# A change to a kernel

A Trainium2 kernel in raw Bass. Each change is traced through the code before it is run; then its result is given, and at the end why.

## The inputs

From the reference program:

~~~python
D_MODEL = 2048
BATCH = 1
SEQ = 256
DEPTH = 1
HEAD_DIM = 64
ATTN_HEADS = D_MODEL // 128
KV_HEADS = ATTN_HEADS // 4
Q_DIM = ATTN_HEADS * HEAD_DIM
KV_DIM = KV_HEADS * HEAD_DIM
WINDOW = 128
ATTN_BLOCK = 128
ROPE_THETA = 10000.0
D_INNER = D_MODEL
SSM_HEAD_DIM = 64
SSM_HEADS = D_INNER // SSM_HEAD_DIM
SSM_GROUPS = 4
D_STATE = 128
CONV_WIDTH = 4
CHUNK = 128
CONV_DIM = D_INNER + 2 * SSM_GROUPS * D_STATE
FFN_HIDDEN = -(-(8 * D_MODEL) // (3 * 256)) * 256
PLE_DIM = 256
IN_DIM = Q_DIM + 2 * KV_DIM + D_INNER + CONV_DIM + SSM_HEADS + 2 * D_MODEL
NORM_EPS = 1e-6
SSM_NORM_EPS = 1e-5
ATTN_WIDTH = D_MODEL // 2
N_Q_HEADS = ATTN_WIDTH // HEAD_DIM
N_KV_HEADS = N_Q_HEADS // 4
GQA_GROUP = N_Q_HEADS // N_KV_HEADS
N_BRANCH = 3
CMP_LEN = 32
CMP_STRIDE = 16
CMP_OVERLAP = CMP_LEN // CMP_STRIDE
SLC_LEN = 64
SLC_TOPK = 16
WINDOW_2 = 512
Q_BLOCK = 64
CONV_CHANNELS = D_MODEL - ATTN_WIDTH
CONV_TAPS = 31
D_MIX = ATTN_WIDTH + CONV_CHANNELS
FFN_CONV_TAPS = 3
def setup_inputs(seed=0):
    out = dict(first_inputs(seed))
    for name, value in second_inputs(seed + 1).items():
        if name != "x":
            out[name + "_2"] = value
    return out
def setup_inputs(seed=0):
    import zlib
    import numpy as np
    out = dict(_drawn_inputs(seed))
    spreads = {}
    factors = {'conv_b': 3.386,
     'd_skip': 3.203,
     'sinks': 7.612,
     'g_ple': 6.527,
     'mix_norm_g_2': 5.321,
     'cmp_pos_2': 2.846,
     'conv_b_2': 20.484,
     'conv_ln_g_2': 18.064,
     'conv_ln_b_2': 37.871,
     'ffn_norm_g_2': 3.89,
     'ffn_conv_b_2': 22.066,
     'final_norm_g_2': 22.075}
    for name, (base, spread) in spreads.items():
        noise = np.random.default_rng([zlib.crc32(name.encode()), seed]).standard_normal(out[name].shape)
        drawn = base * np.exp(spread * noise) if base else spread * noise
        out[name] = __import__('jax').numpy.asarray(drawn.astype(out[name].dtype))
    for name, factor in factors.items():
        out[name] = (out[name] * factor).astype(out[name].dtype)
    return out
~~~

## The kernel

This version passes the check below. Parts that the changes do not touch are left out, as marked.

~~~python
from collections import deque
import numpy as np
import concourse.bass as bass
from concourse import mybir
F32 = mybir.dt.float32
F32R = mybir.dt.float32r
I32 = mybir.dt.int32
ALU = mybir.AluOpType
ACT = mybir.ActivationFunctionType
AXX = mybir.AxisListType.X
ADD, SUB, MUL, MAX, MIN = ALU.add, ALU.subtract, ALU.mult, ALU.max, ALU.min
P = 128
T = 256
D = 2048
KD = D // P
FFN = 5632
NEG = -1e30
NSUB = 4
NRAW = 4
NHL = 5
LEAD = 4
HOLD = 2
LATE = 3
FULL_XBC = 7
MATS = ["rot", "rdup0", "rdup1", "triu", "negT", "dup0", "dup1", "anti", "ident", "ones"]
VECS = [("g_mix", 16), ("cw", 96), ("cb", 24), ("g_ssd", 16), ("dsk", 16), ("g_ffn", 16), ("g_ple", 16),
        ("gm2", 16), ("cw2", 248), ("g_fin", 16), ("cb2", 8), ("lng", 8), ("lnb", 8), ("gf2", 16),
        ("fcw", 264), ("fcb", 88), ("gfin2", 16), ("invf", 1)]
VOFF = {}
_o = 0
for _n, _w in VECS:
    VOFF[_n] = (_o, _w)
    _o += _w
NVEC = _o
class Steps:
    def __init__(self, nc, name, *names):
        self.sem = nc.alloc_semaphore(name)
        self.n = len(names) or 1
        self.place = {s: j + 1 for j, s in enumerate(names)}
    def at(self, i, s=None):
        return i * self.n + (self.place[s] if s is not None else self.n)
class Lane:
    def __init__(self, plan):
        self.plan, self.todo, self.live, self.width = plan, deque(), [], 1
    def extend(self, stages):
        self.todo.extend(stages)
    def step(self):
        while self.todo and len(self.live) < self.width:
            if isinstance(self.todo[0], int):
                if self.live:
                    break
                self.width = self.todo.popleft()
            else:
                name, i, phases = self.todo.popleft()
                self.live.append([name, i, deque(phases)])
        for stage in list(self.live):
            name, i, phases = stage
            if phases:
                ph = phases.popleft()
                if ph is not None:
                    self.plan.append((name, i, ph))
            else:
                self.live.remove(stage)
    def drain(self):
        while self.todo or self.live:
            self.step()
    def holds(self, name, i):
        return any(x[:2] == [name, i] for x in self.live) or any(
            not isinstance(x, int) and x[:2] == (name, i) for x in self.todo)
def stage(name, i, n, late=0, gaps=()):
    out = [None] * late
    for ph in range(n):
        out.append(ph)
        if ph in gaps:
            out.append(None)
# ... lines 76 to 85 stand in the diff
def attn2_stage(t, late):
    return stage("attn2", t, 9, late)
def all_units():
    us = []
    add = lambda *p, **k: us.append(Unit(*p, **k))
    order = lambda i: "turn" if i else "joint"
    wide = (0, 1, 2, 3)
    for i in range(4):
        add("w_in", 0, 16, 256 * i, "U1", "ev_q", i, mode=order(i), mid=(("norm", 0, 0),) if i == 0 else (), hold=2 if i == 0 else 0,
            gens=([stage("rotary", 0, 3), stage("biases", 0, 2)] if i == 0 else []) + [stage("rope_q", i, 2)])
    add("w_in", 0, 16, 1024, "U1", "ev_k", 0, mode="turn", gens2=[stage("full_u1", 0, 4)], gens=[stage("rope_k", 0, 2), stage("rope_k", 1, 2)])
    add("w_in", 0, 16, 1280, "U1", "ev_v", 0, nc=288, more=6656, nat=True, mode="nat",
        gens=[2] + [attn1_stage(t, LATE if t == 1 else 0) for t in range(8)] + [1, stage("cums", 0, 2)])
    for i in range(12):
        add("w_in", 0, 16, 3584 + 256 * i, "U1", "ev_xbc", i, mode="full" if i < FULL_XBC else "turn",
            gens2=[stage("conv4", i, 3)] + ([stage("dt", 0, 2)] if i == 0 else []))
    for i in range(8):
        add("w_in", 0, 16, 6688 + 256 * i, "U1", "ev_ga", i, mode="turn", before=("all",) if i == 0 else (),
            gens=[stage("ssd", g, 6) for g in range(4)] if i == 0 else (), pace=2)
        add("w_attn_br", 0, 8, 256 * i, "AT", "ev_oa", i, mode="turn", pace=2)
    for i in range(8):
        add("w_in", 0, 16, 1536 + 256 * i, "U1", "ev_z", i, mode="turn", banks=wide,
            before=("side",) if i == 0 else ())
    for i in range(8):
        add("w_in", 0, 16, 8736 + 256 * i, "U1", "ev_gs", i, mode="turn", banks=wide, mid=(("norm", 1, 0),) if i == 0 else (),
            hold=HOLD if i == 0 else 0)
    for i in range(8):
        add("w_ssd_br", 0, 16, 256 * i, "YH", "ev_os", i, mode=order(i), banks=wide)
    for i in range(8):
        add("w_o", 0, 16, 256 * i, "MH", "ev_h", i, mode=order(i), banks=wide)
    for half in range(2):
        for i in range(11):
            first = half == 0 and i == 0
            add("w_gate", 0, 16, 256 * (11 * half + i), "F1", "ev_g1", 11 * half + i, banks=wide, mode=order(11 * half + i),
                mid=(("norm", 2, 0),) if first else (), hold=HOLD if first else 0)
            add("w_up", 0, 16, 256 * (11 * half + i), "F1", "ev_u1", 11 * half + i, banks=wide, mode="turn")
        for i in range(8):
            if half and i == 3:
                us[-2].mid = (("load_p", 0, 0),)
# ... lines 125 to 131 stand in the diff
    def ca_cg(i, mode="full", mid=(), **k):
        add("w_in_2", 0, 16, 2608 + 256 * i, "U2", "ev_ca", i, mode=mode, mid=mid[:1] if i else mid, **k)
        add("w_in_2", 0, 16, 3632 + 256 * i, "U2", "ev_cg", i, mode=mode, banks=k.get("banks", (0, 1, 2)),
            mid=(("load_w1", 0, 0),) if i == 0 else (), gens=[stage("full_u2", 0, 4)] if i == 0 else [],
            gens2=[stage("conv31", i, 11)] + ([stage("ln", 0, 7)] if i == 3 else []))
    def k2(br):
        add("w_in_2", 0, 16, 1536 + 512 * br, "U2", "ev_k2", br, mode="full", before=("side",),
            gens=[stage("dup_k2", br, 2)] + ([stage("turn_bias", 0, 4)] if br else []))
    def q2(i, **k):
        add("w_in_2", 0, 16, 256 * i, "U2", "ev_q2", i, mode="full", gens2=[stage("scc", 0, 1), stage("scc", 1, 1)] if i == 0 else [],
            gens=[attn2_stage(2 * i, 0), attn2_stage(2 * i + 1, 2 if i == 0 else 0)], banks=(0, 1), **k)
    ca_cg(0, "one", (("load_pos", 0, 0), ("join", 0, 0)), hold=HOLD)
    add("w_in_2", 0, 16, 1024, "U2", "ev_cmp", 0, mode="full", mid=(("load_w1", 1, 0),),
        gens=[stage("compress", 0, 3, 1)])
    add("w_in_2", 0, 16, 1280, "U2", "ev_cmp", 1, mode="full", mid=(("load_bias", 0, 0),),
        gens=[stage("compress", 1, 3, 1)])
    ca_cg(1)
    k2(0)
    k2(1)
    ca_cg(2)
    add("w_in_2", 0, 16, 1792, "U2", "ev_v2", 0, nat=True)
    add("w_in_2", 0, 16, 1792 + 512, "U2", "ev_v2", 1, nc=304, nat=True, mode="nat")
    q2(0, before=("side", 2))
    ca_cg(3, banks=(0, 1))
    q2(1)
    q2(2)
    q2(3)
    for i in range(8):
        add("w_out_2", 1024, 8, 256 * i, "MXC", "ev_add", i, banks=(0, 1), before=("conv",) if i == 0 else ())
    for i in range(8):
        add("w_out_2", 0, 8, 256 * i, "MXA", "ev_h", 24 + i, mode="turn", banks=wide, before=("side",) if i == 0 else ())
    for half in range(2):
# ... lines 164 to 169 stand in the diff
            add("w_down_2", 2816 * half, 22, 256 * i, "G2", "ev_h" if not half else "ev_fin",
                32 + i if not half else i, banks=wide, k0=22 * half, mode=order(i))
    return us
def pieces(us):
    subs, gb, joins = [], 0, 0
    for n, u in enumerate(us):
        if u.mode not in ("one", "full") and len(u.banks) % 2 == 0:
            gb += gb % 2
        b = u.banks[gb % len(u.banks)]
        gb += 1
        u.bank, u.turn = b, (0, 1)
        if u.mode not in ("one", "full"):
            b2 = u.banks[gb % len(u.banks)]
            gb += 1
            u.turn = (0, 1) if b < b2 else (1, 0)
            u.pair = (min(b, b2), max(b, b2))
            u.bank = None
            u.join = None
            if u.mode != "nat" and u.ev not in ("ev_h", "ev_fin"):
                u.join = joins
                joins += 1
        for ms in (((u.turn[0],), (u.turn[1],)) if u.mode == "turn" else ((0, 1),)):
            step = NSUB * 256 // (u.nc if len(ms) == 2 else P)
            subs += [(n, ms, k, min(step, u.nk - k)) for k in range(0, u.nk, step)]
    return subs
def weight_places(us, subs):
    at, size = [], {}
    for n, ms, k, c in subs:
        u = us[n]
        at.append(size.get(u.w, 0))
        size[u.w] = at[-1] + P * c * (u.nc if len(ms) == 2 else P)
    return at, size
def make_plan(us):
    plan = []
    subs = pieces(us)
    side, conv = Lane(plan), Lane(plan)
    for s in range(NRAW):
        plan.append(("fetch", s, 0))
    nf, ns = NRAW, 0
    for s in range(4):
        plan.append(("seed", s, 0))
        plan.append(("split", s, 0))
        ns += 1
    full = {s for s, x in enumerate(subs) if us[x[0]].mode == "full"}
    side.extend([stage("sum_x", 0, 4)])
    def side_step():
        mark = len(plan)
        side.step()
        new = plan[mark:]
        if any(x[0] == "attn2" and x[2] == 8 and x[1] >= 4 for x in new):
            del plan[mark:]
            for x in new:
                if x[0] == "attn2" and x[2] == 8 and x[1] >= 4:
                    while conv.holds("conv31", x[1] // 2):
                        conv.step()
                plan.append(x)
    held, later = [], []
    for s, (n, ms, k, c) in enumerate(subs):
        u = us[n]
        while nf < len(subs) and nf - NRAW < ns:
            plan.append(("fetch", nf, 0))
            nf += 1
        while ns < len(subs) and ns <= s + LEAD:
            if ns not in full:
                plan.append(("split", ns, 0))
            ns += 1
            if nf < len(subs) and nf - NRAW < ns:
                plan.append(("fetch", nf, 0))
                nf += 1
        if k == 0 and (len(ms) == 2 or ms[0] == u.turn[0]):
            for what in u.before:
                if what == "all":
                    conv.drain()
                    side.drain()
                elif what == "side":
                    side.drain()
                elif what == "conv":
                    while conv.todo or conv.live:
                        conv.step()
                        side_step()
# ... lines 250 to 252 left out
        if k + c == u.nk and (len(ms) == 2 or ms[0] == u.turn[1]):
            u.end = s + 1
            held.append((s + u.hold, n))
            later.append((s + u.hold, n))
# ... lines 257 to 261 left out
        if (s + 1) % u.pace == 0:
# ... lines 263 to 268 left out
def hybrid_block_kernel(nc, a, out):
    units = all_units()
    plan, subs = make_plan(units)
    w_at, _ = weight_places(units, subs)
# ... lines 273 to 360 left out
    PS = nc.alloc_psum_tensor("PS", [P, 8, 512], F32)
# ... lines 362 to 364 left out
    def mat(n):
        i = MATS.index(n)
        return M9[:, i, :] if i < 8 else M2[:, i - 8, :]
# ... lines 368 to 442 left out
    nrm_pe, nrm_d, nrm_a = steps("norm_sums"), steps("norm_d", "ms", "rn"), steps("norm_root")
# ... lines 444 to 477 left out
    cp_pe, cp_d, cp_a = steps("compress_pe", "w1", "w2"), steps("compress_d", "gt", "g", "half", "c0", "c1"), steps(
# ... lines 479 to 482 left out
    gt_d, gt_a = steps("gate_d", "c0", "c1", "half"), steps("gate_a")
# ... lines 484 to 503 left out
        "gate2_a", "t00", "t01", "th"), steps("up2_d", "z", *[f"t{k}{m}" for k in (1, 2) for m in range(2)], "m")
    u2_a = steps("up2_a", "t00", "t01")
    fin_d, res_d = steps("fin_added", "near", "far"), steps("result")
    EMPTIED = {"ev_h": (h_d, None), "ev_pp": (pp_a, None),
               "ev_ca": (ca_d, None), "ev_cg": (cg_d, "a"), "ev_cmp": (cmp_d, "k"), "ev_k2": (k2_d, None),
               "ev_v2": (v2_a, "c1"), "ev_xbc": (evx_d, None), "ev_q2": (q2_d, None), "ev_add": (add_d, None),
               "ev_fin": (fin_d, None)}
    ends = {(u.ev, u.i): u.end for u in units}
    def end_of(ev, i):
        return ends[ev, i]
    ln_after, attn2_after, odd, lnp = {}, {}, None, None
    for kind, i, ph in plan:
        if kind == "attn2" and i % 2 and ph not in (2, 6, 8):
            odd = (i, ph)
            if lnp is not None:
                attn2_after[odd], lnp = lnp, None
        elif kind == "ln" and ph < 2:
            ln_after[ph], lnp = odd, ph
    BANK7 = {0: (a2_d[1], "mb0"), 1: (a2_d[1], "cb1"), 3: (a2_a[1], "pt0"), 4: (a2_d[1], "mb1"), 5: (a2_a[1], "ptc"),
             7: (a2_a[1], "pt1")}
    LN_READ = {0: "mean", 1: "rs"}
    def sync_program(e):
        for i in (0, 2):
            src = a["xT"][512 * i:512 * (i + 1), :].rearrange("(t p) n -> p t n", p=P)
            e.dma_start(H[:, 4 * i:4 * i + 4, :], src).then_inc(x_in[i], 16)
        for kind, s, _ in plan:
            if kind == "load_w1":
                e.wait_ge(sub_done.sem, end_of("ev_pg", 7))
                e.dma_start(W1[s][:, :, :].rearrange("p l e -> p (l e)"), a["cmp_w1"][s]).then_inc(w1_in[s], 16)
            elif kind == "load_bias":
                e.wait_ge(rows_out, 16)
                e.wait_ge(pg_d.sem, pg_d.at(7, "c"))
                e.dma_start(BM[:, :, :], bass.AP(scratch.tensor, 0, [[1, P], [384, 16], [1, T]])).then_inc(bmr_in, 16)
            if kind != "fetch":
                continue
            w = words(s)
            src = a[units[subs[s][0]].w][w_at[s]:w_at[s] + P * w].rearrange("(p f) -> p f", p=P)
            if s >= NRAW:
                if s - NRAW in split_no:
                    e.wait_ge(split_lo.sem, split_no[s - NRAW] + 1)
                else:
                    e.wait_ge(sub_done.sem, s - NRAW + 1)
            e.dma_start(RAW[s % NRAW][:, 0:w], src).then_inc(raw_in[s % NRAW], 16)
        for i in range(8):
            e.wait_ge(res_d.sem, 2 * i + 2)
            e.dma_start(outv[:, 2 * i:2 * i + 2, :], H[:, 2 * i:2 * i + 2, :]).then_inc(stored, 16)
        e.wait_ge(stored, 8 * 16)
    def pool_program(e):
        for z in Z:
            e.memset(z[:, :, 0:30], 0.0).then_inc(pad.sem)
        def rotary(i, ph):
            if ph == 2:
                e.wait_ge(rot_a.sem, rot_a.at(0, "cos"))
                e.dma_start(OHC[:, :], a["ohc"]).then_inc(ohc_in, 16)
        def biases(i, ph):
            if ph == 1:
                e.wait_ge(bias_d.sem, bias_d.at(0, "rv"))
                e.dma_start(scratch, RV[:, :]).then_inc(rows_out, 16)
        def load_p(i, ph):
            e.wait_ge(sub_done.sem, end_of("ev_u1", 21))
            e.dma_start(PPT[:, :, :], a["pT"].rearrange("(t p) n -> p t n", p=P)).then_inc(p_in, 16)
        def load_pos(i, ph):
            e.wait_ge(sub_done.sem, end_of("ev_h", 23))
            for b in BLK:
                e.memset(b[:, :, :], 0.0).then_inc(blank.sem)
            e.dma_start(PSC[0:64, :, :], a["cmp_posT"]).then_inc(pos_k_in, 16)
            e.dma_start(PSC[64:128, :, :], a["cmp_posT"]).then_inc(pos_v_in, 16)
        def join(i, ph):
            e.dma_start(W2[:, 0:2, :], a["cmp_w2"].rearrange("k d e -> d k e")).then_inc(w2_in, 16)
        def evac(n, _):
            u = units[n]
            if u.ev == "ev_xbc" and u.i == FULL_XBC - 1:
                e.wait_ge(sub_done.sem, u.end)
                for i in range(2):
                    src = a["xT"][1024 * i:1024 * (i + 1), :].rearrange("(t p) n -> p t n", p=P)
                    e.dma_start(H[:, 8 * i:8 * i + 8, :], src).then_inc(x_again, 16)
        todo = dict(rotary=rotary, biases=biases, load_p=load_p, load_pos=load_pos, join=join, evac=evac)
        for kind, i, ph in plan:
            if kind in todo:
                todo[kind](i, ph)
# ... lines 584 to 589 stand in the diff
        def emptied(n):
            u = units[n]
            if u.mode in ("joint", "turn") and u.join is not None:
                e.wait_ge(joined.sem, joined.at(u.join))
            elif u.ev == "ev_v":
                e.wait_ge(dt_d.sem, dt_d.at(0, "x1"))
            else:
                st, step = EMPTIED[u.ev]
                e.wait_ge(st.sem, st.at(u.i, step))
                if u.ev == "ev_v2" and u.i == 1:
                    e.wait_ge(gt_d.sem, gt_d.at(0, "c1"))
        def bank_free(n, b):
            prev = held_bank.get(b)
            held_bank[b] = n
            if prev is None:
                if b in (3, 4):
                    e.wait_ge(ssd_a.sem, ssd_a.at(3, "ec3"))
                return
            emptied(prev)
            if b == 2 and units[n].rhs == "MXA" and b not in after_heads:
                e.wait_ge(A["MXA"].lo_made.sem, 8)
                after_heads.add(b)
        def sub(s, _):
# ... lines 613 to 618 stand in the diff
            new = (u.rhs, u.mode == "full", u.k0, k) not in begun
            begun.add((u.rhs, u.mode == "full", u.k0, k))
            if u.mode == "full":
                e.wait_ge(raw_in[s % NRAW], 16 * (s // NRAW + 1))
                if new:
                    e.wait_ge(full_a[u.rhs].sem, k + c)
                w = RAW[s % NRAW][:, :].rearrange("p (t n) -> p t n", n=256)
                for t in range(c):
                    kt = k + t
                    for m in range(2):
                        tok = mm(PS[:, u.bank, m * T:(m + 1) * T], w[:, t, m * P:(m + 1) * P], H[:, kt, :],
                                 kt == 0 and m == 0, kt == u.nk - 1)
                tok.then_inc(sub_done.sem)
                return
            s = split_no[s]
            e.wait_ge(split_lo.sem, s + 1)
            cols = words(split_list[s]) // c
            hi = WH[s % NHL][:, 0:c * cols].rearrange("p (t n) -> p t n", n=cols)
            lo = WL[s % NHL][:, 0:c * cols].rearrange("p (t n) -> p t n", n=cols)
            for t in range(c):
                kt = k + t
                if new:
                    e.wait_ge(x.lo_made.sem, u.k0 + kt + 1)
                firstk, lastk, fin = kt == 0, kt == u.nk - 1, t == c - 1
                if u.mode == "nat":
                    for bb in range(2):
                        o = PS[:, u.pair[bb], 0:u.nc]
                        xh, xl = x.hi(kt)[:, bb * P:(bb + 1) * P], x.lo(kt)[:, bb * P:(bb + 1) * P]
                        mm(o, xh, hi[:, t, :], firstk, False)
                        mm(o, xl, hi[:, t, :], False, False)
                        tok = mm(o, xh, lo[:, t, :], False, lastk)
                elif u.mode != "one":
                    for j, m in enumerate(ms):
                        o = PS[:, u.pair[m], :]
                        mm(o, hi[:, t, j * P:(j + 1) * P], x.both(kt), firstk, False)
                        tok = mm(o[:, 0:T], lo[:, t, j * P:(j + 1) * P], x.hi(kt), False, lastk)
                elif u.nat:
                    b = u.bank
                    for bb in range(2):
                        o = PS[:, b, bb * u.nc:(bb + 1) * u.nc]
                        xh, xl = x.hi(kt)[:, bb * P:(bb + 1) * P], x.lo(kt)[:, bb * P:(bb + 1) * P]
                        mm(o, xh, hi[:, t, 0:u.nc], firstk and bb == 0, False)
                        mm(o, xl, hi[:, t, 0:u.nc], False, False)
                        tok = mm(o, xh, lo[:, t, 0:u.nc], False, lastk)
                else:
                    for m in range(2):
                        o = PS[:, u.bank, m * T:(m + 1) * T]
                        wh, wl = hi[:, t, m * P:(m + 1) * P], lo[:, t, m * P:(m + 1) * P]
                        mm(o, wh, x.hi(kt), firstk and m == 0, False)
                        mm(o, wh, x.lo(kt), False, False)
                        tok = mm(o, wl, x.hi(kt), False, lastk)
                if fin:
                    tok.then_inc(sub_done.sem)
        def norm(j, _):
            o = PS[:, 7, :]
            if j == 0:
                e.wait_ge(mats_in, 32)
            if j == 1:
                e.wait_ge(cum_d.sem, cum_d.at(0, "dse"))
            elif j == 5:
                e.wait_ge(A["MXA"].lo_made.sem, 8)
            elif j:
                e.wait_ge(nrm_d.sem, nrm_d.at(j - 1, "ms"))
            e.wait_ge(sq_d.sem, 8 * j + 8)
            mm(o[:, 0:T], mat("ones"), SQA[:, 0, :], True, False)
            mm(o[:, 0:T], mat("ones"), SQA[:, 1, :], False, True)
            for c in range(2):
# ... lines 686 to 691 stand in the diff
            e.wait_ge(c33_in, 16)
            mm(PS[0:16, 6, 0:384], C33[:, 384:400], C33[:, 0:384]).then_inc(bias_pe.sem)
            e.wait_ge(ohc_in, 16)
            for j in range(30):
                tok = mm(PS[:, 5, j * 16:(j + 1) * 16], OHC[:, j * P:(j + 1) * P], C33[:, 384:400])
            tok.then_inc(bias_pe.sem)
        def rope_q(i, ph):
            if ph:
                return
            e.wait_ge(evq_d.sem, evq_d.at(i))
            if i == 0:
                e.wait_ge(bias_d.sem, bias_d.at(0, "rv"))
            else:
                e.wait_ge(rq_d.sem, rq_d.at(i - 1, "x"))
            mm(PS[:, 6, 0:T], mat("rot"), QT[:, 2 * i, :])
            mm(PS[:, 6, T:512], mat("rot"), QT[:, 2 * i + 1, :]).then_inc(rq_pe.sem)
        def rope_k(t, ph):
            if ph:
                return
            e.wait_ge(evk_d.sem, evk_d.at(0))
            if t == 0:
                e.wait_ge(bias_d.sem, bias_d.at(0, "cbi"))
                e.wait_ge(rq_d.sem, rq_d.at(3, "x"))
            else:
                e.wait_ge(rk_d.sem, rk_d.at(t - 1, "y"))
            for b, n in ((5, "dup"), (6, "rdup")):
                for hp in range(2):
                    tok = mm(PS[:, b, hp * T:(hp + 1) * T], mat(f"{n}{hp}"), KT1[:, t, :])
            tok.then_inc(rk_pe.sem)
        def attn1(t, ph):
            j, u, i = t // 2, t % 2, t // 2
            S0 = (3, 6)[u]
            if ph == 0:
                e.wait_ge(rq_d.sem, rq_d.at(t // 2, "q"))
                e.wait_ge(rk_d.sem, rk_d.at(j // 2, "kd"))
                if i:
                    e.wait_ge(a1_a[u].sem, a1_a[u].at(i - 1, "pt"))
                elif u:
                    e.wait_ge(nrm_d.sem, nrm_d.at(0, "ms"))
                for hh in range(2):
                    q, k = QT[hh * 64:hh * 64 + 64, t, :], KDU[hh * 64:hh * 64 + 64, j, :]
                    mm(PS[:, S0 + hh, 0:128], q[:, 0:128], k[:, 0:128])
                    tok = mm(PS[:, S0 + hh, 128:384], q[:, 128:256], k[:, 0:256])
                tok.then_inc(a1_pe[u].sem)
            elif ph == 2:
                e.wait_ge(a1_a[u].sem, a1_a[u].at(i, "p3"))
                for hh in range(2):
                    for c in range(3):
                        tok = e.transpose(PS[:, S0 + hh, c * 128:(c + 1) * 128],
                                          SX1[u][:, hh, c * 128:(c + 1) * 128], mat("ident"))
                tok.then_inc(a1_pe[u].sem)
            elif ph == 3:
                e.wait_ge(a1_a[u].sem, a1_a[u].at(i, "pt"))
                e.wait_ge(evv_a.sem, evv_a.at(0, "c1"))
                if t:
                    e.wait_ge(A["AT"].lo_made.sem, t)
                else:
                    e.wait_ge(rk_d.sem, rk_d.at(1, "x"))
                for hh in range(2):
                    o = PS[hh * 64:hh * 64 + 64, 5, :]
                    vv = [VN[:, c, j * 64:(j + 1) * 64] for c in range(2)]
                    mm(o[:, 0:128], vv[0], PT1[u][:, hh, 0:128])
                    mm(o[:, 128:256], vv[0], PT1[u][:, hh, 128:256], True, False)
                    tok = mm(o[:, 128:256], vv[1], PT1[u][:, hh, 256:384], False, True)
                tok.then_inc(a1_pe[u].sem)
        def cums(i, ph):
            if ph:
                return
            o = PS[:, 7, :]
            e.wait_ge(dt_d.sem, dt_d.at(0))
            e.wait_ge(a1_a[1].sem, a1_a[1].at(3, "pt"))
            for c in range(2):
                mm(o[:, c * 32:(c + 1) * 32], mat("triu"), AN[:, c, :])
            mm(o[:, 64:96], mat("ones"), AN[:, 0, :]).then_inc(cum_pe.sem)
        def ssd(g, ph):
            Bt, Ct = BCT[:, g, :], BCT[:, 4 + g, :]
            def decays(n):
                c, hf = n // 2, n % 2
                h0, bb = 8 * g + 4 * hf, 3 + hf
                if n < 2:
# ... lines 772 to 774 left out
                for i in range(4):
                    tok = mm(PS[:, bb, i * P:(i + 1) * P], AN[:, c, h0 + i:h0 + i + 1].broadcast_to([P, P]),
                             mat("triu"))
                tok.then_inc(ssd_pe.sem)
            if ph == 0:
# ... lines 780 to 785 left out
                for c in range(2):
                    for i in range(4):
                        tok = e.transpose(PS[:, 3 + c, i * P:(i + 1) * P], XS[:, 4 * g + i, c * P:(c + 1) * P],
                                          mat("ident"))
# ... lines 790 to 792 left out
                e.transpose(PS[:, 5, 0:P], Bt[:, 0:P], mat("ident"))
# ... lines 794 to 820 left out
        def join(i, _):
# ... lines 822 to 825 left out
            mm(o[:, 0:T], mat("ones"), SQB[:, 0, :], True, False)
            mm(o[:, 0:T], mat("ones"), SQB[:, 1, :], False, True)
            for c in range(2):
                mm(o[:, T + c:T + c + 1], SQB[:, 0, c * P:(c + 1) * P], mat("ones")[:, 0:1], False, False)
                tok = mm(o[:, T + c:T + c + 1], SQB[:, 1, c * P:(c + 1) * P], mat("ones")[:, 0:1], False, True)
            tok.then_inc(jn_pe.sem)
        def turn_bias(_, i):
# ... lines 833 to 837 left out
            for b in range(2):
                h = 4 * i + 2 * b
                tok = mm(PS[:, 3 + b, :], mat("anti"), BM[:, h:h + 2, :])
            tok.then_inc(tb_pe.sem)
        def compress(kv, ph):
# ... lines 843 to 854 left out
            elif kv == 0:
                e.wait_ge(cp_d.sem, cp_d.at(0, "half"))
# ... lines 857 to 861 left out
            else:
                e.wait_ge(cp_d.sem, cp_d.at(1, "half"))
# ... lines 864 to 870 left out
        def dup_k2(br, ph):
# ... lines 872 to 879 left out
            for t in range(2):
                for hp in range(2):
                    tok = mm(PS[:, 5 + t, hp * T:(hp + 1) * T], mat(f"dup{hp}"), KTC[:, t, :])
# ... lines 883 to 888 left out
        def ln(_, ph):
            o = PS[:, 7, 0:T]
            if ph == 0:
                e.wait_ge(scc_d.sem, 8)
                after_odd(0)
                mm(o, mat("ones"), SCC).then_inc(ln_pe.sem)
            elif ph == 1:
                e.wait_ge(ln_d.sem, ln_d.at(0, "q7"))
                after_odd(1)
                mm(o, mat("ones"), SCC).then_inc(ln_pe.sem)
        def attn2(t, ph):
# ... lines 900 to 910 left out
            def turn():
                for hh in range(2):
                    for c in range(3):
                        tok = e.transpose(PS[:, S0 + hh, c * 128:(c + 1) * 128], SX[:, hh, c * 128:(c + 1) * 128],
                                          mat("ident"))
# ... lines 916 to 955 left out
            elif ph == 5:
                e.wait_ge(d.sem, d.at(i, "cx1"))
                e.wait_ge(d.sem, d.at(i, "mb1"))
                for hh in range(2):
                    for b in range(2):
                        tok = e.transpose(PS[0:15, S0 + hh, b * P:(b + 1) * P], SC[:, hh, b, :], mat("ident"))
# ... lines 962 to 1454 left out
    def vector_program(e):
# ... lines 1456 to 1491 left out
        def norm(j, _, eps=1e-6):
# ... lines 1493 to 1680 left out
        def ssd(g, ph):
            Ct = BCT[:, 4 + g, :]
            hd = "p (h d) -> p h d"
            def decays(n):
# ... lines 1685 to 1690 left out
                tt(dk[:, :, :], bv, four(mat("negT")), ADD).then_inc(ssd_d.sem)
# ... lines 1692 to 1895 left out
        def compress(kv, ph):
# ... lines 1897 to 1899 left out
            if ph == 1:
                e.wait_ge(cp_pe.sem, cp_pe.at(kv, "w1"))
                if kv:
                    e.wait_ge(st, cp_d.at(0, "half"))
# ... lines 1904 to 2022 left out
        def attn2(t, ph):
# ... lines 2024 to 2043 left out
            def scale(br):
# ... lines 2045 to 2047 left out
                if br == 0:
                    e.wait_ge(gt_d.sem, gt_d.at(0, "half"))
# ... lines 2050 to 2226 left out
def _stream(x):
# ... lines 2228 to 2231 left out
    for (n, ms, k, c), o in zip(subs, at):
# ... lines 2233 to 2237 left out
        if u.more:
            piece = np.concatenate([rows[:, c0:c0 + 256], rows[:, u.more:u.more + nc - 256]], 1)
# ... lines 2240 to 2279 left out
~~~

## The check

Each version is built for the chip and then run in the instruction-level simulator with its race detector on. The run must end, and the outputs must be finite and agree with the reference within bounds. A version can fail by a data race, a semaphore race, a deadlock, NaN or inf, wrong values, a read of memory that it has not written, or a refusal by the build. The simulator fills memory that was never written with NaN and refuses most reads of bytes that still belong to an earlier tile. The race detector takes semaphore waits and drains, with what follows from them, as order. Queue order serves between TensorE's matmuls and transposes, except in the row-tile case below; on another engine it does not order a compute instruction's write after an earlier compute instruction's read, whatever the distance. It also counts as data races, when nothing orders them, two engines on one PSUM bank and 32-partition quadrant, reads included; two matmuls from different row tiles of one tiling mode into one bank and quadrant; and two Pool instructions in which different Q7 cores both read or both write the same 16 partitions, the cores being counted from each operand's start partition. A wait on an engine's compute instruction covers its earlier compute instructions. Most reads of SBUF or PSUM bytes last written under another tensor's name are refused, padding included.

## Change 1, to the kernel above

~~~diff
--- before.py
+++ after.py
@@ -76,10 +76,10 @@
     return (name, i, out)
 class Unit:
     def __init__(self, w, row0, nk, c0, rhs, ev, i, nc=256, more=0, nat=False, gens=(), gens2=(), before=(), mid=(),
-                 banks=(0, 1, 2), pace=1, hold=0, k0=0, mode="one"):
+                 banks=(0, 1, 2), pace=1, hold=0, k0=0, mode="one", settle=False):
         self.w, self.row0, self.nk, self.c0, self.rhs, self.ev, self.i = w, row0, nk, c0, rhs, ev, i
         self.nc, self.nat, self.gens, self.gens2 = nc, nat, list(gens), list(gens2)
-        self.mode, self.more = mode, more
+        self.mode, self.more, self.settle = mode, more, settle
         self.before, self.mid, self.banks, self.pace, self.hold, self.k0 = before, mid, banks, pace, hold, k0
 def attn1_stage(t, late):
     return stage("attn1", t, 4, late, (1, 2))
@@ -125,7 +125,7 @@
                 for j in range(8):
                     add("w_ple_proj", 0, 2, 256 * j, "PH", "ev_pp", j, banks=wide)
             add("w_down", 2816 * half, 22, 256 * i, "G1", "ev_h", 8 + 8 * half + i, banks=wide, k0=22 * half,
-                mode=order(i))
+                mode=order(i), settle=half == 1 and i == 3)
     for i in range(8):
         add("w_ple_gate", 0, 16, 256 * i, "P1H", "ev_pg", i, mode=order(i), mid=(("norm", 3, 0),) if i == 0 else (),
             hold=HOLD if i == 0 else 0, banks=wide)
@@ -164,6 +164,7 @@
         for i in range(11):
             first = half == 0 and i == 0
             add("w_up_2", 0, 16, FFN + 256 * (11 * half + i), "F2", "ev_g2", 11 * half + i, banks=wide, mode=order(11 * half + i),
+                settle=half == 0 and i == 2,
                 mid=(("norm", 5, 0),) if first else (), hold=HOLD if first else 0)
             add("w_up_2", 0, 16, 256 * (11 * half + i), "F2", "ev_u2", 11 * half + i, banks=wide, mode="turn")
         for i in range(8):
@@ -584,6 +585,9 @@
     def tensor_program(e):
         def mm(o, l, r, start=True, stop=True):
             return e.matmul(o, l, r, start=start, stop=stop, skip_group_check=True)
+        def settle():
+            for _ in range(6):
+                e.transpose(PS[:, 5, 0:P], mat("ident"), mat("ident"))
         begun = set()
         held_bank = {}
         after_heads = set()
@@ -613,6 +617,8 @@
             n, ms, k, c = subs[s]
             u = units[n]
             x = A[u.rhs]
+            if k == 0 and u.settle:
+                settle()
             if k == 0:
                 for b in [u.bank] if u.mode in ("one", "full") else [u.pair[m] for m in ms]:
                     bank_free(n, b)
@@ -686,6 +692,8 @@
                 mm(o[:, T + c:T + c + 1], SQA[:, 0, c * P:(c + 1) * P], mat("ones")[:, 0:1], False, False)
                 tok = mm(o[:, T + c:T + c + 1], SQA[:, 1, c * P:(c + 1) * P], mat("ones")[:, 0:1], False, True)
             tok.then_inc(nrm_pe.sem)
+            if j in (1, 2, 3, 5):
+                settle()
         def biases(i, ph):
             if ph:
                 return
~~~

### Trace

1. The hunks, in order.
   - `Unit` gains a `settle` flag, default False. It touches no memory.
   - The `w_down` unit with half 1 and i = 3 (`ev_h` 19) gets the flag.
   - The gate unit of `w_up_2` with half 0 and i = 2 (`ev_g2` 2) gets the flag.
   - `settle()` in `tensor_program` issues six transposes of `mat("ident")` into `PS[:, 5, 0:P]`. That is bank 5, bytes 0 to 511 of its 2048, all four quadrants, with no increment and no wait.
   - `sub` calls it when `k == 0 and u.settle`, before `bank_free`.
   - `norm` calls it after the `nrm_pe` increment for j in 1, 2, 3, 5.

2. Python-level checks. The added keyword follows `mode="one"`, and both call sites pass it by name. In the `w_down` call `half == 1 and i == 3` is a bool. In `w_up_2` the keyword sits once beside `mid` and `hold`. `settle` is a local of `tensor_program`, defined before `sub` and `norm`, while the attribute is `u.settle`, so neither hides the other. `pieces` and `weight_places` do not read the flag, so plan, weight layout and semaphore totals are unchanged.

3. How often it fires. `order(3)` is "turn", so `w_down` has subs with ms (0,) and (1,) separately. The step is 4*256/128 = 8 with nk = 22, so k runs 0, 8, 16 per half. `k` is the local index, not `k0 = 22`, so k == 0 is met twice, giving twelve transposes. For `ev_g2` 2, nk = 16 gives k = 0, 8 for each half, again twelve. Each of the four norms adds six.

4. Operand legality. `mat("ident")` has index 8, so it is `M2[:, 0, :]`, a [128,128] SBUF region. The output is [128,128] in one bank. The kernel already transposes `SX1`, `XS` and `Bt` with this same identity into fp32 `PS`. The new element is that the transposed data is also the matrix. Could its dtype differ from `PS`? The allocation of `M2` is left out. `mat("ones")` from the same tile multiplies fp32 sums in `norm`, and `ident` pairs with those transposed tiles, so the printed uses are consistent with F32.

5. Is the identity written by then, and still alive? `norm` 0 on this queue waits `mats_in` 32, and attention and ssd transposes use `ident` before `norm` 1. The last settle is at `ev_g2` 2, shortly after `norm` 5, which reads `ones` from the same M2. Attention 2 uses `ident` up to just before. No printed line writes M2 under another name, and reads beside reads make no race.

6. Norm 1 at bank 5. The last users of bank 5 before it are the ssd stages: `e.transpose(PS[:, 5, 0:P], Bt[:, 0:P], ...)` and possibly the omitted ones. `ev_z` 0 has `before=("side",)`, so every ssd phase is placed in the plan before the z units. `ev_gs` 0 follows eight z units and carries `norm` 1. Can a VectorE or ScalarE read of bank 5 still be open when the settle starts? `norm` waits `sq_d` at 8*1+8 = 16 before its own sums. Those squares are of the ssd output gated with z, which is derived from all ssd results. A wait on a VectorE instruction covers its earlier ones, and ScalarE copies feeding the results are reached through VectorE's waits. The emptied z banks, through `joined`, add further order. The exact last ScalarE reader lies in left-out lines, but its product has to be consumed on the way to these squares.

7. Norms 2 and 3. Between `norm` 1 and `norm` 2 the units use `banks=wide`, (0, 1, 2, 3), and the norm sums use bank 7. No lane stage is generated for these stretches, so nothing new enters bank 5. The order of step 6 carries forward on the TensorE queue. The same holds for the twelve transposes at `w_down` i = 3: the units around it, `w_gate`, `w_up`, `w_ple_proj` and `w_down`, have banks 0 to 3. They neither read bank 5 nor hold a result there.

8. Norm 4 is outside the list. Its region is followed by `join`, compress and `dup_k2` work, the last writing `5 + t`. The last earlier settle is in `norm` 3, on the same queue. Those later writers start their own groups with start=True, and TensorE queue order serves between these TensorE instructions, which share one row tile. The readers wait on later TensorE increments, which cover the settles. So no stale reader meets a settle write there.

9. Norm 5. Attention 2 is the last heavy user of bank 5 before it, and its bank 5 traffic is partly left out. `ev_h` 24 drains the side lane with `before=("side",)`, eight `w_out_2` units later follow in MXA form, and `norm` 5 comes after them. Does anything on VectorE or ScalarE remain reading bank 5? `norm` has `e.wait_ge(A["MXA"].lo_made.sem, 8)`, all eight head pairs finished, plus `sq_d` at 48. These squares are of H after the `ev_h` additions, which need MXA products. Every bank 5 result of the heads flows into those operands, so its reads precede. The settle at `ev_g2` 2 stands behind the same waits.

10. Accumulation state. The Trainium skill's PSUM page says first_mm clears the bits of the whole bank over the written quadrants. Is a group open in bank 5 at any settle? Sub groups are in 0 to 3, norm sums are in 7, and the lanes holding bank 5 groups are drained at each point. At `w_down` and `ev_g2` the call comes before the unit's first matmul, and the other open bank is also in 0 to 3. No partial sum is touched.

11. Bank and row-tile conflicts. All operands span 128 partitions from 0, so there is one row tile. While the norm result is read by VectorE or ScalarE from bank 7, the settle writes bank 5. While `ev_gs`, `ev_h` or `ev_g2` banks are read, those are 0 to 3. Same-bank overlap is absent in both cases.

12. Semaphores. The transposes carry no increment, so `nrm_pe` and `sub_done` counts remain as expected. They also wait for nothing, so no cycle can form. The results of the transposes are never read, so values do not change.

13. Weighing. The riskiest new access is the `norm` 5 settle in bank 5 after attention 2, closed by `A["MXA"].lo_made.sem` at 8 with `sq_d` at 48. `norm` 1 is second, closed by `sq_d` at 16. What remains is a ScalarE reader in left-out lines or a dtype of M2. The forecast is that the version passes.

Verdict before the run: it passes the check (chance of passing: 88 in 100).

### Result

The version passed the check. It also gave the right result on a Trainium2 chip.

## Why change 1 passed

A near version failed with a data race:

~~~text
PsumBankConflict: PSUM bank conflict (core 0): DVE READ(PS) and the earlier PE WRITE(PS) both use PSUM bank 7, partitions 0-31, and nothing orders them: the earlier instruction is PE instruction #2740 and engine DVE is only synchronized with PE instructions through #2734.
Prior Instruction I-15777 :  PE Matmult out=[dt.float32@PS_set+3968:[[4096, 128], [1, 128]]] in=[dt.float32@M2_72_set:[[256, 128], [1, 128]], dt.float32@M2_72_set:[[256, 128], [1, 128]]] start_tensor_calc=True stop_tensor_calc=True is_transpose=True tile_size=(128, 128) tile_position=(0, 0) 
[cut]
~~~

From that version to this one:

~~~diff
--- before.py
+++ after.py
@@ -588,5 +588,5 @@
         def settle():
             for _ in range(6):
-                e.transpose(PS[:, 7, 384:512], mat("ident"), mat("ident"))
+                e.transpose(PS[:, 5, 0:P], mat("ident"), mat("ident"))
         begun = set()
         held_bank = {}
~~~

The easiest break is `settle()` straight after `tok.then_inc(nrm_pe.sem)` in `norm`. Its six transposes carry no increment and no wait, so they run while another engine reads the norm sums in `PS[:, 7, :]`. The line that keeps this right is `e.transpose(PS[:, 5, 0:P], mat("ident"), mat("ident"))`: the discarded output goes to bank 5, not bank 7.

The near version wrote `PS[:, 7, 384:512]`. The message places the write at element 3968, which is 7*512 + 384, with both operands from M2. DVE was ordered only through PE #2734, while the conflicting write is #2740, six later. That fits the six transposes behind the instruction carrying `nrm_pe`; the reader is likely the DVE read of the norm sums. The columns lie past the sums at 0:T, T and T + 1, but the check and the Trainium skill's PSUM page count bank and quadrant, not address.

Bank 5 must itself be quiet. The lane users seen in print are drained by `before=("side",)` ahead of `ev_z` 0 and of `ev_h` 24. `norm` also waits for `sq_d` at 8*j + 8, and for `lo_made` at 8 when j is 5. The neighbouring units use `wide`, banks 0 to 3.

The trace in hindsight. The forecast was right. Step 11 decided it: the norm sums are read in bank 7 while the settle writes bank 5, the very difference from the near version. Steps 6, 7 and 9 supplied the other half, that earlier bank 5 users are done. Step 10 is wrong in one clause: `k == 0` is met once per half, as step 3 says, so the second six transposes at `w_down` and `ev_g2` come after the unit's first-half matmuls, not before its first matmul. That does no harm, since those matmuls write banks 0 to 3. Steps 6 and 9 rested on left-out lines for the last bank 5 readers and for what the squares are made from. Step 4 inferred the dtype of `M2`. The pass settles the ordering in the simulator and that the build accepts the operands; the chip run gave the right result.

To carry over. When dummy TensorE writes are added right after a counted increment, check the whole target bank against readers released by that increment, not just the columns, and check that the bank's earlier readers are ordered before.
